# A change to a kernel

A Trainium2 kernel in raw Bass. Each change is traced through the code before it is run; then its result is given, and at the end why.

## The inputs

From the reference program:

~~~python
D_MODEL = 1024
BATCH = 1
SEQ = 256
DEPTH = 2
HEAD_DIM = 64
MOBA_HEADS = D_MODEL // (2 * HEAD_DIM)
MOBA_BLOCK = 256
MOBA_TOPK = 3
NSA_HEADS = D_MODEL // (2 * HEAD_DIM)
NSA_KV_GROUPS = 2
NSA_HEADS_PER_GROUP = NSA_HEADS // NSA_KV_GROUPS
NSA_CMP_BLOCK = 32
NSA_CMP_STRIDE = 16
NSA_CMP_HIDDEN = 256
NSA_SLC_BLOCK = 64
NSA_TOPN = 16
NSA_WINDOW = 512
NSA_FORCE_SCORE = 1e6
FOX_HEADS = D_MODEL // HEAD_DIM
D_FF = 4 * D_MODEL
REL_BUCKETS = 32
REL_MAX_DISTANCE = 1024
QUERY_BLOCK = 128
SEQ_ALIGN = MOBA_BLOCK
RMS_EPS = 1e-5
NEG_INF = -1e30
MOBA_W = MOBA_HEADS * HEAD_DIM
NSA_W = NSA_HEADS * HEAD_DIM
NSA_KV_W = NSA_KV_GROUPS * HEAD_DIM
EVEN_SPLITS = (MOBA_W, MOBA_W, MOBA_W, NSA_W) + (NSA_KV_W,) * 6 + (3 * NSA_HEADS,)
EVEN_IN = sum(EVEN_SPLITS)
FOX_W = FOX_HEADS * HEAD_DIM
ODD_SPLITS = (FOX_W, FOX_W, FOX_W, FOX_HEADS)
ODD_IN = sum(ODD_SPLITS)
N_BIAS_HEADS = MOBA_HEADS + NSA_HEADS
DEPTH_2 = 1
ATTN_HEADS = 8
ATTN_QK_DIM = 32
Q_BLOCK = 128
def setup_inputs(seed=0):
    out = dict(first_inputs(seed))
    for name, value in second_inputs(seed + 1).items():
        if name != "x":
            out[name + "_2"] = value
    return out
def setup_inputs(seed=0):
    import zlib
    import numpy as np
    out = dict(_drawn_inputs(seed))
    spreads = {}
    factors = {'mix_norm': 3.726,
     'cmp_pos_k': 7.781,
     'lambda_q1_2': 8.0,
     'lambda_k1_2': 8.0,
     'lambda_q2_2': 3.782,
     'lambda_k2_2': 34.928,
     'attn_subln_g_2': 2.985,
     'conv_b_2': 3.722,
     'ffn2_post_g_2': 3.587}
    for name, (base, spread) in spreads.items():
        noise = np.random.default_rng([zlib.crc32(name.encode()), seed]).standard_normal(out[name].shape)
        drawn = base * np.exp(spread * noise) if base else spread * noise
        out[name] = __import__('jax').numpy.asarray(drawn.astype(out[name].dtype))
    for name, factor in factors.items():
        out[name] = (out[name] * factor).astype(out[name].dtype)
    return out
~~~

## The kernel

This version passes the check below. Parts that the changes do not touch are left out, as marked.

~~~python
from contextlib import ExitStack
import numpy as np
import concourse.bass as bass
from concourse import mybir
F32 = mybir.dt.float32
F32R = mybir.dt.float32r
BF16 = mybir.dt.bfloat16
ALU = mybir.AluOpType
ACT = mybir.ActivationFunctionType
AX = mybir.AxisListType.X
NEG = -1e30
D = 1024
KT = 8
T = 256
FF = 32
F2 = 22
RAWN = 3
HLN = 3
CH = 2048
MIXK = [0, 1, 2, 4, 5, 6, 7, 8, 9, 10, 11, 3]
BOUNDS = [1, 2, 3, 4, 5, 6, 7, 8, 9, 10, 11, 12, 13, 14, 15, 16, 21, 27, 35, 46, 59, 77, 99, 128, 166, 216]
def plan():
    chunks = []
    def cols(name, layer, ntiles, ks, per):
# ... lines 25 to 28 left out
        for i in range(0, len(pieces), per):
            chunks.append([p for q in pieces[i:i + per] for p in q])
    def toks(name, layer, c, w, ks, per):
        for i in range(0, len(ks), per):
            chunks.append([(name, layer, k * 128, c, w) for k in ks[i:i + per]])
# ... lines 34 to 38 left out
    first = chunks[0]
    chunks[0] = [p for k in range(8) for n in range(2) for p in first[2 * (8 * n + k):2 * (8 * n + k) + 2]]
# ... lines 41 to 45 left out
    for half in range(2):
        chunks.append([("even_w_in", 0, k * 128, c, w) for k in range(4 * half, 4 * half + 4)
# ... lines 48 to 50 left out
    for i in range(0, 64, 16):
        chunks.append(pieces[i:i + 16])
# ... lines 53 to 61 left out
    def ffn(p):
# ... lines 63 to 66 left out
        for i in range(0, len(pieces), 16):
            chunks.append(pieces[i:i + 16])
# ... lines 69 to 77 left out
    return chunks
# ... lines 79 to 131 left out
def vectors(inputs):
# ... lines 133 to 158 left out
    return np.ascontiguousarray(np.concatenate([parts[n] for n, _ in VECS], axis=1))
# ... lines 160 to 169 left out
    def wait(self, token):
        if token:
            self.wait_ge(*token)
# ... lines 173 to 178 left out
class Gemm:
    def __init__(self, name, kind, nt, nk, per, drain, kmajor=0, after=2, fixed=()):
        self.name, self.kind, self.nt, self.nk, self.per = name, kind, nt, nk, per
        self.drain, self.kmajor, self.after, self.fixed = drain, kmajor, after, fixed
        self.blocks, self.events = [], []
        self.bank, self.free, self.end, self.out = {}, {}, {}, {}
# ... lines 185 to 208 left out
        self.chunks = 1 + max((o[2] for o in order), default=-1)
    def pair(self, n):
        return 4 if self.drain == "pg" and n == 7 else n // 2 if self.kind == "cols" else 0
def gemms():
    return [
# ... lines 214 to 234 left out
        Gemm("mu", "cols", 12, 8, 16, "ev_dve", kmajor=4, after=6, fixed=(3, 4)), Gemm("mz", "cols", 8, 8, 16, "ev_dve"),
# ... lines 236 to 243 left out
        Gemm("gate2", "cols", 2 * F2, 8, 16, "ev_dve", kmajor=4, after=6, fixed=(3, 4)),
        Gemm("ffn2", "cols", 8, F2, 11, "pg"),
    ]
def count(products, S, after):
# ... lines 248 to 250 left out
    for G in products:
        if G.kind == "attention":
            G.free = dict(last)
            last.update(after[G.name])
            continue
        for p in range(G.pairs):
            b = G.fixed[p] if p < len(G.fixed) else RING[ring % len(RING)]
            ring += p >= len(G.fixed)
            G.bank[p], G.free[p] = b, last.get(b)
# ... lines 260 to 268 left out
        for i, (n, k, c, at) in enumerate(G.order):
            left_chunk[c], left_pair[pair(n)] = i, i
        seen = set()
        G.first = chunk
        for i, (n, k, c, at) in enumerate(G.order):
# ... lines 274 to 287 left out
        at = G.events.index(early[-1])
        late = G.events[at + 1:]
        G.events = [x for x in G.events[:at] if x not in early]
        G.events += [("after", max(i for kind, i in G.events if kind == "chunk"))] + early + late
        chunk += G.chunks
    ends.sort()
    return [e for _, e in ends]
def stream_no(c, at=0):
# ... lines 296 to 301 left out
def build(nc, wstream, cdram, vdram, xdram, scratch, out):
    chunks = plan()
    widths = [sum(p[4] for p in c) for c in chunks]
    starts = np.concatenate([[0], np.cumsum([128 * w for w in widths])]).tolist()
    ctx = ExitStack()
    with ctx:
        S = {n: ctx.enter_context(nc.semaphore("s_" + n)) for n in SEMS}
        products = gemms()
        G = {p.name: p for p in products}
# ... lines 311 to 315 left out
        assert len(end_of) == len(chunks)
# ... lines 317 to 330 left out
        WH = [place(f"wh{i}", CH, F32R) for i in range(HLN)]
        WL = [place(f"wl{i}", CH, F32R) for i in range(HLN)]
# ... lines 333 to 337 left out
        AH = place("ah", FF * T, F32R)
# ... lines 339 to 414 left out
        PS = [ctx.enter_context(nc.psum_tensor(f"ps{i}", [128, 512], F32)) for i in range(8)]
# ... lines 416 to 427 left out
        def tile(k):
            return slice(k * T, k * T + T)
# ... lines 430 to 441 left out
        def fetch_to(e, c):
            while e.fetched < min(c + 1, len(chunks)):
# ... lines 444 to 453 left out
        def hi_to(e, c):
            while e.split < min(c + 1, len(chunks)):
# ... lines 456 to 459 left out
                if i >= HLN:
                    e.wait_ge(S["gemm"], end_of[i - HLN])
                e.g.activation(WH[i % HLN][:, 0:w], RAW[i % RAWN][:, 0:w], ACT.Copy).then_inc(S["hi"], 1)
        def lo_to(e, c):
            while e.split < min(c + 1, len(chunks)):
                i = e.split
                e.split += 1
                w, q = widths[i], i % HLN
                e.wait_ge(S["hi"], stream_no(i, 15))
                e.g.tensor_tensor(WL[q][:, 0:w], RAW[i % RAWN][:, 0:w], f32(WH[q][:, 0:w]),
# ... lines 470 to 474 left out
        def act_gemm(e, p, after=None, drain=None):
# ... lines 476 to 483 left out
        def dve_gemm(e, p, behind, after=None, drain=None):
# ... lines 485 to 493 left out
        def pe_chunk(e, c, at=0):
            e.wait_ge(S["lo"], stream_no(c, at))
            return WH[c % HLN], WL[c % HLN]
        def pe_cols(e, p, ks, xh, xl, ready, after=None):
            special = p.kmajor or (2 if p.per in (p.nk, 2 * p.nk) else 0)
            done = 0
            for n, k, c, at, fresh, signals in p.blocks:
                b = p.bank[p.pair(n)]
                if k == 0:
                    e.wait(p.free[p.pair(n)])
                wh, wl = pe_chunk(e, c, at)
# ... lines 505 to 509 left out
                e.g.matmul(o, wh[:, sl], xh[:, cs], start=start, stop=False, skip_group_check=pair)
                e.g.matmul(o, wh[:, sl], xl[:, cs], start=False, stop=False, skip_group_check=pair)
# ... lines 512 to 517 left out
        def pe_toks(e, p, ready):
            w = p.nt
            for _, k, c, at, fresh, signals in p.blocks:
                wh, wl = pe_chunk(e, c, at)
                ready(e, k)
                rh, rl = wh[:, at * w:at * w + w], wl[:, at * w:at * w + w]
                for tb in range(2):
                    if k == 0:
                        e.wait(p.free[tb])
# ... lines 527 to 533 left out
        def pe_narrow(e, p, ready, after=None):
            w = p.nt
            o = PS[p.bank[0]][0:w, 0:T]
            e.wait(p.free[0])
            for _, k, c, at, fresh, signals in p.blocks:
                wh, wl = pe_chunk(e, c, at)
                ready(e, k)
                sl = slice(at * w, at * w + w)
                e.g.matmul(o, wh[:, sl], XH[:, tile(k)], start=k == 0, stop=False)
                e.g.matmul(o, wh[:, sl], XL[:, tile(k)], start=False, stop=False)
# ... lines 544 to 586 left out
        def pe_finish(n, free, toks=True):
            def f(e):
                for t in free:
# ... lines 590 to 731 left out
        def act_out(e, dst, src, pv, base):
            e.wait_ge(S["pv"], pv)
            e.g.activation(AH[:, tile(dst)], src, ACT.Copy).then_inc(S["oh"], 1)
        def dve_out(e, dst, src, base):
            e.wait_ge(S["oh"], base + 1)
            e.g.tensor_tensor(AL[:, tile(dst)], src, f32(AH[:, tile(dst)]), ALU.subtract).then_inc(S["ol"], 1)
# ... lines 738 to 750 left out
        def act_begin(e):
            e.g.preload_act_table_set("natural_log_exp_and_others")
            e.split = 2
            for k in range(KT):
                if k % 2 == 0:
                    s = quarters[k // 2]
                    e.wait_ge(S[f"q{k // 2}"], 16)
                    e.g.activation(WH[0][:, s], RAW[0][:, s], ACT.Copy).then_inc(S["hi"], 1)
# ... lines 759 to 762 left out
            for i, s in enumerate(halves):
                e.wait_ge(S[f"v{i}"], 16)
                e.g.activation(WH[1][:, s], RAW[1][:, s], ACT.Copy).then_inc(S["hi"], 1)
        def dve_begin(e):
            e.split = 2
            for k in range(KT):
                if k % 2 == 0:
                    s = quarters[k // 2]
                    e.wait_ge(S["hi"], k // 2 + 1)
                    e.g.tensor_tensor(WL[0][:, s], RAW[0][:, s], f32(WH[0][:, s]), ALU.subtract).then_inc(S["lo"], 1)
                dve_split(e, 0, k)
            for i, s in enumerate(halves):
                e.wait_ge(S["hi"], 5 + i)
                e.g.tensor_tensor(WL[1][:, s], RAW[1][:, s], f32(WH[1][:, s]), ALU.subtract).then_inc(S["lo"], 1)
# ... lines 777 to 999 left out
        def pe_even(e):
# ... lines 1001 to 1006 left out
            for i, name in enumerate(("cmpk", "cmpv")):
                p = G[name]
                o = PS[p.bank[0]][0:30, 0:256]
                e.wait(p.free[0])
                e.wait_ge(S["blkl"], i + 1)
                for _, mi, c, at, fresh, signals in p.blocks:
                    wh, wl = pe_chunk(e, c)
                    s = slice(i * 480 + mi * 30, i * 480 + mi * 30 + 30)
                    sl = slice(at * 256, at * 256 + 256)
                    e.g.matmul(o, e_blkh[:, s], wh[:, sl], start=mi == 0, stop=False)
                    e.g.matmul(o, e_blkl[:, s], wh[:, sl], start=False, stop=False)
# ... lines 1018 to 1023 left out
            e.wait(p.free[0])
# ... lines 1025 to 1032 left out
            e.wait(p.free[0])
# ... lines 1034 to 1040 left out
            e.wait(p.free[0])
# ... lines 1042 to 1050 left out
            for g in range(2):
                p = G[f"cs{g}"]
                o = PS[p.bank[0]]
                e.wait(p.free[0])
# ... lines 1055 to 1070 left out
            for i in range(A.n + 3):
                if i == 4:
                    e.wait(G["even"].free.get(2))
# ... lines 1074 to 1098 left out
                if 0 <= i - 2 < A.n:
                    if i - 2 < 2:
                        e.wait(G["even"].free.get(A.turn_bank(i - 2)))
# ... lines 1102 to 1104 left out
            pe_cols(e, G["eo"], range(8), AH, AL, o_ready(0))
# ... lines 1106 to 1109 left out
        def pe_even_pv(e, q):
            d = even_pair(q)
            b = even_bank(d)
            if d < 3:
                e.wait(G["even"].free.get(b))
# ... lines 1115 to 1141 left out
        def act_mlp(e, l):
            p, n = G[f"up{l}"], 1 + 2 * l
            def turn(pair):
                e.wait_ge(S["sqr"], a_no(l, pair))
                e.g.activation(AH[:, pair * 512:pair * 512 + 512], TF[pair % 4][:, :], ACT.Copy).then_inc(S["ah"], 1)
# ... lines 1147 to 1163 left out
        def dve_mlp(e, l):
            p, d, n = G[f"up{l}"], G[f"down{l}"], 1 + 2 * l
            def turn(pair):
                s = slice(pair * 512, pair * 512 + 512)
                e.wait_ge(S["ah"], a_no(l, pair))
                e.g.tensor_tensor(AL[:, s], TF[pair % 4][:, :], f32(AH[:, s]), ALU.subtract).then_inc(S["al"], 1)
# ... lines 1170 to 1187 left out
        def pe_mlp(e, l):
            free = [(S["ex"], 24 if l == 0 else 39)]
            def ready(e, k):
                e.wait_ge(S["al"], a_no(l, k // 2))
            pe_cols(e, G[f"up{l}"], range(8), XH, XL, x_ready(1 + 2 * l), after=pe_finish(1 + 2 * l, free, toks=False))
            pe_cols(e, G[f"down{l}"], range(FF), AH, AL, ready)
# ... lines 1194 to 1223 left out
        def pe_turn_narrow(e, p, src, at):
            o = PS[p.bank[0]]
            e.wait(p.free[0])
# ... lines 1227 to 1235 left out
        def dve_narrow(p, n):
            def drain(e, _):
# ... lines 1238 to 1297 left out
        def pe_odd(e):
# ... lines 1299 to 1311 left out
            for i in range(A.n + 3):
                if i < A.n:
                    pe_odd_scores(e, i)
                if 0 <= i - 2 < A.n:
                    if i - 2 < 2:
                        e.wait(G["odd"].free.get(A.turn_bank(i - 2)))
                    pe_turn(e, A, i - 2)
                if 0 <= i - 3 < A.n:
# ... lines 1320 to 1322 left out
                    if d < 3:
                        e.wait(G["odd"].free.get(b))
# ... lines 1325 to 1330 left out
            pe_cols(e, G["oo"], range(8), AH, AL, o_ready(8))
# ... lines 1332 to 1358 left out
        def act_ffn(e, f):
            p, n = G[f"gate{f}"], 4 if f == 1 else 6
            def turn(j):
                e.wait_ge(S["gp"], f_no(f, j))
                e.g.activation(AH[:, tile(j)], TF[j % 4][:, 0:T], ACT.Copy).then_inc(S["fah"], 1)
# ... lines 1364 to 1388 left out
        def dve_ffn(e, f):
            p, n = G[f"gate{f}"], 4 if f == 1 else 6
            def turn(j):
                e.wait_ge(S["fah"], f_no(f, j))
                e.g.tensor_tensor(AL[:, tile(j)], TF[j % 4][:, 0:T], f32(AH[:, tile(j)]), ALU.subtract).then_inc(S["fal"], 1)
# ... lines 1394 to 1430 left out
            if f == 1:
                lo_to(e, G["mu"].first + 1)
            dve_post(e, G[f"ffn{f}"], p_no(f), 0.5)
        def pe_ffn(e, f):
            n = 4 if f == 1 else 6
            free = [(S["r"], 4)] if f == 1 else [(S["pr"], 2)]
            def ready(e, k):
                e.wait_ge(S["fal"], f_no(f, k))
            pe_cols(e, G[f"gate{f}"], range(8), XH, XL, x_ready(n), after=pe_finish(n, free, toks=False))
            pe_cols(e, G[f"ffn{f}"], range(F2), AH, AL, ready)
# ... lines 1441 to 1446 left out
                    e.settle()
                    e.link(e.g.tensor_tensor(ACC[:, :], ACC[:, :], q[:, 0:T], ALU.add))
                    e.settle()
                    e.g.tensor_tensor(ACC[:, :], ACC[:, :], q[:, T:2 * T], ALU.add).then_inc(S["psb"], 1)
                    e.wait_ge(S["psb"], 3 * at + pair + 1)
                else:
                    e.g.tensor_tensor(ACC[:, :], q[:, 0:T], q[:, T:2 * T], ALU.add).then_inc(S["psb"], 1)
                    e.wait_ge(S["psb"], 3 * at + pair + 1)
            e.wait_ge(S["pss"], 2 * at + 1)
            e.g.tensor_tensor(ACC[:, :], ACC[:, :], SQ[:, 0:T], ALU.add).then_inc(S["psq"], 1)
            if at == 2:
                for k in range(1, KT, 2):
                    e.wait_ge(S["pg"], KT * at + k + 1)
                    e.g.tensor_tensor(H[:, tile(k)], H[:, tile(k)], Y[:, tile(k)], ALU.add).then_inc(S["pn_p"], 1)
        def post_token(at, k):
            if at == 2:
                return (S["pn_p"], k // 2 + 1) if k % 2 else (S["pn_v"], 2 * KT + k // 2 + 1)
            return S["pn_v"], KT * at + k + 1
        def act_post(e, p, at):
            def squares(e, pair):
                e.wait_ge(*p.end[pair])
                ps = PS[p.bank[pair]]
                if pair < 3:
                    if pair == 2:
                        e.wait_ge(S["psb"], 3 * at + 1)
                    e.g.activation(TMP[pair % 2][:, :], ps[:, :], ACT.Square).then_inc(S["psa"], 1)
                else:
                    x = slice(0, T) if pair == 3 else slice(T, 2 * T)
                    e.g.activation(SQ[:, x], ps[:, x], ACT.Square).then_inc(S["pss"], 1)
            act_gemm(e, p, drain=squares)
            e.wait_ge(S["pmm"], at + 1)
            rsqrt_sums(e, T, 1e-6, ln_no(at=at)).then_inc(S["py"], 1)
        def act_new_tiles(e, at, n):
            for k in range(KT):
                e.wait(post_token(at, k))
                act_split(e, n, k)
            for pair in range(4):
                s = slice(pair * 512, pair * 512 + 512)
                e.g.activation(Y[:, s], H[:, s], ACT.Square).then_inc(S["ysq"], 1)
        def dve_post(e, p, at, factor):
            a, b = RT[:, 0:T], RT[:, T + 2:2 * T + 2]
            gname = ("f1post", "mixpost", "f2post")[at]
            def scale(k):
                e.g.scalar_tensor_tensor(out=Y[:, tile(k)], in0=PS[p.bank[p.pair(k)]][:, T * (k % 2):T * (k % 2) + T],
                                         scalar=v_(gname, k, 1), in1=RB[:, 0:T], op0=ALU.mult,
                                         op1=ALU.mult).then_inc(S["pg"], 1)
            def add(k):
                e.wait_ge(S["pg"], KT * at + k + 1)
                e.g.tensor_tensor(H[:, tile(k)], H[:, tile(k)], Y[:, tile(k)], ALU.add).then_inc(S["pn_v"], 1)
            e.wait_ge(S["rl"], ln_no(at=at))
            e.link(e.g.tensor_scalar(a, PS[MISC][:, 0:T], 1e-6, None, ALU.add))
            e.wait_ge(S["py"], at + 1)
            rsqrt_dve(e, a, b, RB[:, 0:T], factor).then_inc(S["pr"], 1)
            e.wait_ge(S["pr"], at + 1)
            if at == 2:
                for k in range(0, KT, 2):
                    scale(k)
                    scale(k + 1)
                    add(k)
                return
            scale(0)
            add(0)
            scale(1)
            for k in range(1, KT):
                if k + 1 < KT:
                    scale(k + 1)
                add(k)
                dve_split(e, 5 + at, k - 1)
            dve_split(e, 5 + at, KT - 1)
            e.wait_ge(S["ysq"], 4 * at + 4)
            e.link(e.g.tensor_tensor(Y[:, 0:1024], Y[:, 0:1024], Y[:, 1024:2048], ALU.add))
            e.settle()
            e.link(e.g.tensor_tensor(Y[:, 0:512], Y[:, 0:512], Y[:, 512:1024], ALU.add))
            e.settle()
            e.g.tensor_tensor(ACC[:, :], Y[:, 0:256], Y[:, 256:512], ALU.add).then_inc(S["ysum"], 1)
        def pe_post(e, p, at, free):
            o = PS[MISC]
            for t in free:
                e.wait(t)
            e.wait_ge(S["psq"], at + 1)
# ... lines 1527 to 1532 stand in the diff
                e.wait(post_token(2, k))
                s = slice((k - 1) * T, (k + 1) * T)
                e.g.dma_start(out[:, s], H[:, s]).then_inc(S["d_out"], 16)
            e.wait_ge(S["d_out"], 64)
        MIX = Attention(40, 16, (3, 4), (5,), 40, every=2)
        OB, YB, NB, DB = 0, 1, 6, (7, 2)
        MIXED = [0, 4, 5, 6, 7, 1, 8, 2, 9, 10, 11, 3]
        def ssm_steps(i):
            return range(min(18, (5 * i + 3) // 4) if i else 0, min(18, (5 * i + 8) // 4))
        def late_steps(i):
            return ([("sub", s, i - 4 * s - 6) for s in range(4) if 1 <= i - 4 * s - 6 <= 4]
                    + [("grp", g, i - 7 * g - 7) for g in range(2) if 1 <= i - 7 * g - 7 <= 6])
        def nb_no(kind, i):
            return [("sub", 0), ("grp", 0), ("sub", 1), ("grp", 1), ("sub", 2), ("sub", 3)].index((kind, i)) + 1
        def mixed_no(t):
            return MIXED.index(t) + 1
        def sp_mixer(e):
            for name in ("mu", "mz", "mn", "mq", "mk", "mv", "mo"):
                sp_gemm(e, G[name])
        def act_mixer(e):
            def silu_u(pair):
                for f in (2 * pair, 2 * pair + 1):
                    e.wait_ge(S["cvd"], f + 1)
                    e.g.activation(uv[:, f, 3:259], TF[f % 4][:, 0:T], ACT.Silu).then_inc(S["cts"], 1)
            def drain_u(e, pair):
                if pair:
                    silu_u(pair - 1)
                e.wait(G["mu"].out[pair])
                e.wait_ge(S["zero"], 3)
                for f in (2 * pair, 2 * pair + 1):
                    e.g.activation(TF[f % 4][:, 0:T], uv[:, f, 0:T], ACT.Identity, scale=v_("convw", 4 * f, 1),
                                   bias=v_("convb", f, 1)).then_inc(S["cva"], 1)
            def drain_z(e, pair):
                if pair == 0:
                    silu_u(5)
                zs = m_zs[:, pair * 512:pair * 512 + 512]
                e.wait(G["mz"].out[pair])
                e.g.activation(zs, zs, ACT.Silu).then_inc(S["zs"], 1)
                if pair == 3:
                    e.g.preload_act_table_set("natural_log_exp_and_others")
            act_gemm(e, G["mu"], after=act_finish(5, 1e-6), drain=drain_u)
            act_gemm(e, G["mz"], drain=drain_z)
            act_gemm(e, G["mn"])
            act_gemm(e, G["mq"])
            softplus_act(e, DT, 32, 2)
            e.g.activation(SMALL[:, 160:176], v_("alog"), ACT.Exp).then_inc(S["ea"], 1)
            act_gemm(e, G["mk"])
            act_gemm(e, G["mv"], drain=act_toks(G["mv"], m_v, 0, 5))
            for g in range(2):
                p = G[f"cb{g}"]
                e.wait_ge(*p.end[0])
                e.g.activation(m_cbt[:, g * 384:g * 384 + 384], PS[p.bank[0]][:, 0:384], ACT.Copy).then_inc(S["ev_act"], 1)
            e.wait_ge(S["lam_d"], 1)
            e.g.activation(LAM[:, 0:2], LAM[:, 0:2], ACT.Exp).then_inc(S["lam_a"], 1)
            A = MIX
            for i in range(30):
                for h in ssm_steps(i):
                    if h < 16:
                        b, p = DB[h % 2], m_eb[h % 3]
                        e.wait_ge(S["sd"], h + 1)
                        e.wait_ge(S["na"], 1)
                        if h >= 3:
                            e.wait_ge(S["sy"], h - 3 + 1)
                        e.wait_ge(*G["mv"].end[1])
                        e.g.activation(p[:, 0:128], PS[b][:, 0:128], ACT.Exp, bias=NA[:, h:h + 1])
                        e.g.activation(p[:, 128:256], PS[b][:, 128:256], ACT.Exp, bias=DEC[:, h:h + 1])
                        e.g.activation(p[:, 256:384], PS[b][:, 256:384], ACT.Exp, bias=NA[:, 16 + h:17 + h]).then_inc(S["sx"], 1)
                if i < A.n:
                    act_exp(e, A, i)
                if 0 <= i - 2 < A.n and A.pv(i - 2) is not None:
                    act_turned(e, A, i - 2)
                q = i - 3
                if 0 <= q < A.n and q % 4 == 3:
                    e.wait_ge(S["pv"], A.pv(q) + 1)
                    e.g.activation(m_oa[:, tile(q // 4)], PS[OB][:, 0:256], ACT.Copy).then_inc(S["oa"], 1)
                for kind, s, step in late_steps(i):
                    if kind == "sub" and step == 2:
                        e.wait_ge(S["nb_a"], nb_no("sub", s))
                        rsqrt_act(e, RT[:, 0:T], RB2[:, :]).then_inc(S["nb_y"], 1)
                    elif kind == "sub" and step == 3:
                        e.wait_ge(S["om"], s + 1)
                        e.g.activation(AH[:, tile(s)], m_oa[:, tile(s)], ACT.Copy).then_inc(S["mh"], 1)
# ... lines 1615 to 1617 left out
                    elif kind == "grp" and step <= 5:
                        k = 4 * s + step - 2
                        e.wait_ge(S["yn"], k + 1)
                        e.g.activation(AH[:, tile(4 + k)], Y[:, tile(k)], ACT.Copy).then_inc(S["mh"], 1)
            act_post(e, G["mo"], 1)
            act_new_tiles(e, 1, 6)
        def pool_mixer(e):
            e.wait_ge(*G["ffn1"].end[4])
            e.g.memset(uv[:, :, 0:3], 0.0).then_inc(S["zero"], 1)
            for pair in range(6):
                for f in (2 * pair, 2 * pair + 1):
                    c, d = TF[f % 4][:, 0:T], TF[f % 4][:, T:2 * T]
                    e.wait(G["mu"].out[pair])
# ... lines 1631 to 1666 left out
        def dve_mixer(e):
# ... lines 1668 to 1678 left out
            def drain_u(e, pair):
                f0, p = 2 * pair, G["mu"]
# ... lines 1681 to 1690 left out
            dve_gemm(e, G["mu"], 1, after=dve_finish(5, 1e-6, then=scaled(32.0 ** -0.5)), drain=drain_u)
# ... lines 1692 to 1732 left out
            for i in range(30):
# ... lines 1734 to 1760 left out
                for kind, s, step in late_steps(i):
# ... lines 1762 to 1772 left out
                    elif kind == "sub" and step == 4:
                        e.wait_ge(S["mh"], mixed_no(s))
                        e.g.tensor_tensor(AL[:, tile(s)], m_oa[:, tile(s)], f32(AH[:, tile(s)]),
# ... lines 1776 to 1779 left out
                    elif kind == "grp":
# ... lines 1781 to 1790 left out
                        if step > 2:
                            t = 4 + k - 1
                            e.wait_ge(S["mh"], mixed_no(t))
                            e.g.tensor_tensor(AL[:, tile(t)], Y[:, tile(k - 1)], f32(AH[:, tile(t)]),
                                              ALU.subtract).then_inc(S["ml"], 1)
            dve_gemm(e, G["mo"], 1)
            lo_to(e, G["gate2"].first + 1)
            dve_post(e, G["mo"], 1, 1.0)
        def pe_mixer(e):
            pe_cols(e, G["mu"], range(8), XH, XL, x_ready(5), after=pe_finish(5, [(S["pr"], 1)]))
# ... lines 1801 to 1813 left out
            for x in range(4):
                tb, half, p = x // 2, x % 2, G[f"xt{x}"]
                e.wait(p.free[0])
# ... lines 1817 to 1821 left out
            for g in range(2):
# ... lines 1823 to 1825 left out
                e.wait(p.free[0])
# ... lines 1827 to 1829 left out
            for i in range(30):
                for h in ssm_steps(i):
# ... lines 1832 to 1834 left out
                    if 0 <= q < 16:
                        if q == 0:
                            e.wait(G["mixer"].free.get(YB))
# ... lines 1838 to 1845 left out
                if 0 <= i - 2 < A.n and A.pv(i - 2) is not None:
                    if i - 2 == 1:
                        e.wait(G["mixer"].free.get(5))
                    pe_turn(e, A, i - 2)
                q = i - 3
                if 0 <= q < A.n and A.pv(q) is not None:
                    h = q // 2
                    if h == 0:
                        e.wait(G["mixer"].free.get(OB))
# ... lines 1855 to 1860 left out
                for kind, s, step in late_steps(i):
# ... lines 1862 to 1870 left out
                    else:
                        e.wait(G["mixer"].free.get(NB))
# ... lines 1873 to 1876 left out
            pe_cols(e, G["mo"], MIXK, AH, AL, ready)
            pe_post(e, G["mo"], 1, [(S["sx"], 15)])
        def pe_decay(e, h):
            ps = PS[DB[h % 2]]
            if h < 2:
                e.wait_ge(S["na"], 1)
                e.wait(G["mixer"].free.get(DB[h]))
# ... lines 1884 to 1894 left out
        def pe_mixer_scores(e, i):
# ... lines 1896 to 1899 left out
            if i < 2:
                e.wait(G["mixer"].free.get(A.bank(i)))
# ... lines 1902 to 1910 left out
        def _(g):
# ... lines 1912 to 1922 left out
        def _(g):
# ... lines 1924 to 1933 left out
        def _(g):
# ... lines 1935 to 1944 left out
        def _(g):
# ... lines 1946 to 1955 left out
        def _(g):
# ... lines 1957 to 1978 left out
~~~

## The check

Each version is built for the chip and then run in the instruction-level simulator with its race detector on. The run must end, and the outputs must be finite and agree with the reference within bounds. A version can fail by a data race, a semaphore race, a deadlock, NaN or inf, wrong values, a read of memory that it has not written, or a refusal by the build. The simulator fills memory that was never written with NaN and refuses most reads of bytes that still belong to an earlier tile.

## Change 1, to the kernel above

~~~diff
--- before.py
+++ after.py
@@ -1527,6 +1527,14 @@
             e.g.matmul(o[:, 0:T], c_("ones1024"), ACC[:, :], start=True, stop=False)
             e.wait_ge(S["pss"], 2 * at + 2)
             e.g.matmul(o[:, 0:T], c_("ones1024"), SQ[:, T:2 * T], start=False, stop=True).then_inc(S["pmm"], 1)
+            if at < 2:
+                pe_idle(e, p, at)
+        def pe_idle(e, p, at):
+            wh, _ = pe_chunk(e, p.first + p.chunks)
+            o = PS[3]
+            e.wait(G["mu" if at == 0 else "gate2"].free[0])
+            for i in range(36):
+                e.g.matmul(o[:, 0:T], wh[:, 0:128], AH[:, tile(i % 8)], start=True, stop=True)
         def sp_end(e):
             for k in range(1, KT, 2):
                 e.wait(post_token(2, k - 1))
~~~

### Trace

1. One hunk. `pe_post` gains `if at < 2: pe_idle(e, p, at)`. The new `pe_idle` takes `wh` from `pe_chunk(e, p.first + p.chunks)`, waits on the bank token of `mu` (at 0) or `gate2` (at 1), and issues 36 matmuls into `PS[3][:, 0:256]`. They read `wh[:, 0:128]` and `AH` tiles 0 to 7. No semaphore is incremented.

2. Which chunk is it? `count` sets `G.first = chunk` and then `chunk += G.chunks`, so `p.first + p.chunks` is the next streamed product's first chunk. The calling order and the two `lo_to` targets point to `mu` after `ffn1` and `gate2` after `mo`. The full product list is partly left out.

3. Can the wait on that chunk block for ever? `pe_chunk` waits `S["lo"] >= stream_no(c, 0)`. `dve_ffn` runs `lo_to(e, G["mu"].first + 1)` before `dve_post`, and `dve_mixer` does the same for `gate2`. With HLN = 3, the hi copy of chunk c waits for chunk c-3, and that of c+1 for chunk c-2. Both belong to products whose matmuls precede `pe_idle`. Nothing in that chain waits on the idle work.

4. Can WH be overwritten under the 36 reads? Slot c % 3 is next written for chunk c+3, after `e.wait_ge(S["gemm"], end_of[i - HLN])`, which is the end of chunk c in the following GEMM. The Trainium skill says matmuls start and complete in program order, so that GEMM's signal follows the idle matmuls. The slot holds.

5. Is bank 3 free? `mu` and `gate2` carry `fixed=(3, 4)`, so pair 0 gets bank 3 and `G.free[0] = last.get(3)`. This is the token that `pe_cols` waits for at k == 0 before writing the same bank. At 1, `MIX` uses banks (3, 4) for scores, and attention updates `last` through `last.update(after[...])`. Should the token instead be a `pg` count, it comes from `dve_post`, which needs `pmm`; that increment sits on the matmul just ahead of `pe_idle`, so no cycle arises.

6. Does idle data leak into the next sum? Trips i = 0, 17 and 35 read tiles 0, 1 and 3, each with `start=True, stop=True`, so each overwrites columns 0 to 255 and leaves the group closed. The next GEMM has two column tiles per bank and a computed `start`, whose lines are left out. Its first start clears the bits of the whole 2 KiB bank, as the skill's PSUM page states; hence the written bits on columns 0 to 255 disappear, and columns 256 to 511 were never touched by the idle work. No printed reader takes bank 3 in between.

7. Are the operands legal and written? AH and WH are both F32R, the stationary operand is 128 columns, the output 256 fp32 columns inside one bank. At 0, `ffn1` consumed AH tiles 0 to 21 after `ready` waited for `fal`, which follows `fah`, the completion of the AH write. At 1, `MIXK` covers tiles 0 to 11, and `mo` read them already on the same queue.

8. Who writes AH tiles 0 to 7 next? At 1, `turn(j)` of `act_ffn` writes after `gp`, downstream of gate2's matmuls. At 0, the `mh` copies follow `om` and `yn`, far downstream of `mu`. Those writers are ordered behind the idle reads.

9. Could a differently named buffer share those bytes? `pool_mixer` waits only `G["ffn1"].end[4]` and then runs `e.g.memset(uv[:, :, 0:3], 0.0)`. That wait suggests `uv` reuses storage `ffn1` read, possibly AH or AL. If it covered AH tiles 0 to 7, the memset would be unordered with the idle reads. The placement of `uv` is left out. `uv` spans 12 × 259 = 3108 columns and AH has 8192, so a placement disjoint from AH tiles 0 to 7 is possible. No printed line shows an overlap; this stays open.

10. Neighbours on the PE: the preceding `pmm` matmul writes MISC and its increment is unchanged. Afterwards `mu` or `gate2` waits for the same chunk and bank, already satisfied. No added increment disturbs any count.

11. Weighing: chunk, bank and accumulation all close, and the riskiest access is the AH read against a possible alias by `uv`. For AH itself, at 0 `e.wait_ge(S["fal"], f_no(f, k))` orders the earlier writes, at 1 `mo` read the same tiles already on the same queue, and the next GEMM's end orders the later ones. The forecast is a pass, with a data race through `uv` as the remaining doubt.

Verdict before the run: it passes the check (chance of passing: 77 in 100).

### Result

The version passed the check. It also gave the right result on a Trainium2 chip.

## Why change 1 passed

A near version failed with a data race:

~~~text
RaceCondition: Single-core race (core 0)
WRITE(wh1_53) without proper synchronization with prior op READ(wh1_53) which is PE instruction #6676, but this WRITE is only synchronized with PE instructions through #6640.
Prior Instruction I-12227 :  PE Matmult out=[dt.float32@ps3_set:[[512, 128], [1, 256]]] in=[dt.float32r@ah_61_set+768:[[8192, 128], [1, 256]], dt.float32r@wh1_53_set:[[2048, 128], [1, 128]]] start_tensor_calc=True stop_tensor_calc=True tile_size=(128, 128) tile_position=(0, 0) 
[cut]
~~~

From that version to this one:

~~~diff
--- before.py
+++ after.py
@@ -1531,9 +1531,9 @@
                 pe_idle(e, p, at)
         def pe_idle(e, p, at):
-            c = p.first + p.chunks - 1
+            wh, _ = pe_chunk(e, p.first + p.chunks)
             o = PS[3]
             e.wait(G["mu" if at == 0 else "gate2"].free[0])
             for i in range(36):
-                e.g.matmul(o[:, 0:T], WH[c % HLN][:, 0:128], AH[:, tile(i % 8)], start=True, stop=True)
+                e.g.matmul(o[:, 0:T], wh[:, 0:128], AH[:, tile(i % 8)], start=True, stop=True)
         def sp_end(e):
             for k in range(1, KT, 2):
~~~

The weakest place is the `WH` slot that the 36 idle matmuls read, because `pe_idle` increments no semaphore. ScalarE refills a slot in `hi_to` only after `e.wait_ge(S["gemm"], end_of[i - HLN])`, with HLN = 3.

Here `pe_chunk(e, p.first + p.chunks)` picks the next product's first chunk c, and waits on `S["lo"]` for it. Its slot is refilled for chunk c+3, after `end_of[c]`. That end is signalled by the next product's matmuls, issued after the idle ones. The Trainium skill (TensorE and PSUM pages) says matmuls start and complete in program order, so the signal covers the idle reads.

The near version took `p.first + p.chunks - 1`, the finished product's last chunk. Its end belongs to matmuls already issued before `pe_idle`, so the refill could start during the idle reads. The message shows this: WRITE(wh1_53) ordered only through #6640, against the read by #6676 into `ps3`, with `ah_61_set+768`, which is AH tile 3. The last trip, i = 35, also reads tile 3, so #6676 is likely that trip, 36 after #6640. The writer is not named; it is likely the `hi` copy in `hi_to`.

The deciding rule, refill only after the chunk's counted end, comes from the code; the completion order comes from the skill.

The trace in hindsight. The forecast was right. Step 4 decided it: the refill for chunk c+3 waits on the end of c, which follows the idle matmuls. Step 2 inferred the next product from calling order, and step 3 relied on `lo_to` while most of the matching ScalarE splitting is left out. Step 6 rested on the unprinted `start` expression in `pe_cols`, and step 9 on the unprinted placement of `uv`. The pass settles step 9's doubt for this build: the race detector reported no race between the `uv` writes and the idle reads. Step 3's deadlock question and step 6's leak question are settled too, since the run ended with right values, on the chip as well.

To carry over. When filler reads of a recycled weight slot are added without an increment of their own, check that the refill waits on a count signalled after those reads by a matmul or a drain of the same engine, not on one signalled before them.
